# A change to a kernel

A Trainium2 kernel in Tile for eight cores. Each change is traced through the code before it is run; then its result is given, and at the end why.

## The inputs

From the reference program:

~~~python
D_MODEL = 1024
BATCH = 1
SEQ = 512
DEPTH = 2
EXPAND = 2
D_INNER = EXPAND * D_MODEL
D_POOL = D_INNER // 2
D_SB = D_INNER - D_POOL
POOL_WINDOWS = (2, 4, 8, 16)
N_POOL_GROUPS = len(POOL_WINDOWS)
POOL_GROUP = D_POOL // N_POOL_GROUPS
SB_HEAD_DIM = 64
SB_HEADS = D_SB // SB_HEAD_DIM
SB_BLOCK = 128
CONV_WIDTH = 3
D_CONV = D_INNER
D_IN_EVEN = D_POOL + 3 * D_SB + D_INNER
D_IN_ODD = 3 * D_CONV + D_INNER
N_EVEN = (DEPTH + 1) // 2
N_ODD = DEPTH // 2
EPS = 1e-6
kernel_name = "hybrid_pool_stickbreak_shortconv_adaln"
_drawn_inputs = setup_float32
def setup_float32(seed: int = 0) -> dict:
    key = jax.random.key(0)
    ks = jax.random.split(key, 16)
    f32 = jnp.float32
    D = D_MODEL
    nrm = lambda k, shp, sc: jax.random.normal(k, shp, f32) * sc
    return {
        "x": nrm(ks[0], (BATCH, SEQ, D), 1.0),
        "c": nrm(ks[1], (BATCH, D), 1.0),
        "norm_g": 1.0 + nrm(ks[2], (DEPTH, D), 0.02),
        "ada_w": nrm(ks[3], (DEPTH, D, 3 * D), 0.1 * D ** -0.5),
        "ada_b": nrm(ks[4], (DEPTH, 3 * D), 0.01),
        "even_w_in": nrm(ks[5], (N_EVEN, D, D_IN_EVEN), D ** -0.5),
        "pool_w": nrm(ks[6], (N_EVEN, N_POOL_GROUPS, POOL_GROUP, POOL_GROUP), POOL_GROUP ** -0.5),
        "pool_scale": 1.0 + nrm(ks[7], (N_EVEN, D_POOL), 0.02),
        "even_w_out": nrm(ks[8], (N_EVEN, D_INNER, D), D_INNER ** -0.5),
        "odd_w_in": nrm(ks[9], (N_ODD, D, D_IN_ODD), D ** -0.5),
        "conv_w": nrm(ks[10], (N_ODD, CONV_WIDTH, D_CONV), CONV_WIDTH ** -0.5),
        "conv_b": nrm(ks[11], (N_ODD, D_CONV), 0.01),
        "odd_w_out": nrm(ks[12], (N_ODD, D_INNER, D), D_INNER ** -0.5),
        "final_g": 1.0 + nrm(ks[13], (D,), 0.02),
    }
def setup_float32(seed=0):
    import zlib
    import numpy as np
    out = dict(_drawn_inputs(seed))
    spreads = {}
    factors = {'ada_b': 2.971, 'pool_scale': 19.607, 'conv_b': 25.831, 'final_g': 7.533}
    for name, (base, spread) in spreads.items():
        noise = np.random.default_rng([zlib.crc32(name.encode()), seed]).standard_normal(out[name].shape)
        drawn = base * np.exp(spread * noise) if base else spread * noise
        out[name] = __import__('jax').numpy.asarray(drawn.astype(out[name].dtype))
    for name, factor in factors.items():
        out[name] = (out[name] * factor).astype(out[name].dtype)
    return out
def setup_inputs():
    return {k: jnp.asarray(v).astype(jnp.bfloat16) for k, v in setup_float32(0).items()}
~~~

## The kernel

This version passes the check below.

~~~python
import numpy as np
import ml_dtypes
import concourse.bass as bass
from concourse import mybir
from concourse.libnrt import get_dma_mask_from_physical
from concourse.replica_groups import PhysicalAddress, logical_to_physical_core_id
BF = mybir.dt.bfloat16
F32 = mybir.dt.float32
A = mybir.AluOpType
F = mybir.ActivationFunctionType
G = [list(range(8))]
PAIRS = [[(0, 1), (2, 3), (4, 5), (6, 7)], [(0, 4), (1, 5), (2, 6), (3, 7)]]
EPS = 1e-6
P = 128
C8 = ("core_a", "core_b", "hbm")
def input_shard_spec():
    return {
        "c": (None, C8),
        "ada_w": (None, C8, None),
        "pool_scale": (None, C8),
        "pool_w": (None, ("core_a", "core_b"), None, "hbm"),
        "conv_w": (None, None, C8),
        "conv_b": (None, C8),
        "odd_w_out": (None, C8, None),
    }
def const_tables():
    i = np.arange(P)
    ident = np.eye(P)
    tri = np.where(i[:, None] >= i[None, :], -1.0, 0.0)
    ones = -np.ones((P, P))
    mask = np.where(i[:, None] >= i[None, :], -30000.0, 0.0)
    mean = np.full((P, P), 1.0 / 1024)
    cb = np.concatenate([ident, tri, ones, mask, mean], axis=1).astype(ml_dtypes.bfloat16)
    blk = (i[:, None] % 32 == i[None, :] % 32).astype(np.float32)
    pools = []
    for w in (2, 4, 8, 16):
        t, s = i[:, None], i[None, :]
        band = (t <= s) & (t > s - w)
        d0 = np.where(band, 1.0 / np.minimum(s + 1, w), 0.0) - np.eye(P)
        d = np.where(band, 1.0 / w, 0.0) - np.eye(P)
        s16 = np.arange(16)[None, :]
        cor = np.where((t - P) > s16 - w, 1.0 / w, 0.0)
        pools.append(np.concatenate([d0, d, cor], axis=1))
    pt = np.stack(pools).astype(ml_dtypes.bfloat16)
    return cb, blk, pt
def kernel(tc, ins, outs):
    nc = tc.nc
    x = ins["x"]
    out = outs[0]
    cb_np, blk_np, pt_np = const_tables()
    cb_d = nc.inline_tensor(cb_np, name="cb_tab")
    blk_d = nc.inline_tensor(blk_np, name="blk_tab")
    pt_d = nc.inline_tensor(pt_np, name="pt_tab")
    with tc.sbuf_pool(name="sb", bufs=1) as sb, tc.psum_pool(name="ps", bufs=4) as pp:
        def ps(name, dt=F32, tag="w"):
            return pp.tile([P, 512 if dt == F32 else 1024], dt, name=name, tag=tag)
        ada_r = [sb.tile([P, 8, n], F32, name=f"ada_r{n}") for n in (16, 32)]
        pr = [[[sb.tile([P, 8, 64], BF, name=f"pr{l}{h}{b}") for b in range(4)] for h in range(2)] for l in range(2)]
        h1_r = [sb.tile([P, 8, 256], BF, name=f"h1_r{h}") for h in range(2)]
        fin_r = [sb.tile([P, 8, 256], BF, name=f"fin_r{h}") for h in range(2)]
        bufs = [*ada_r, *[t for l in pr for h in l for t in h], *h1_r, *fin_r]
        def after(ld, inst):
            if inst is not None:
                tc.add_manual_dep(ld.ins, inst.ins.name, mybir.DependencyInfo(mybir.DependencyClass.Sync, mybir.DependencyReason.DATA), reason="pace loads")
        def dma(dst, src, eng=None, gate=None):
            after((eng or nc.sync).dma_start(out=dst, in_=src), gate)
        def load(name, shape, src, eng=None, gate=None):
            t = sb.tile(shape, BF, name=name)
            dma(t[:], src, eng, gate)
            return t
        def load_x(i, eng=None, gate=None):
            return load(f"x{i}", [P, 1024], x[0, i * P:(i + 1) * P, :], eng, gate)
        nc.scalar.preload_act_table_set("exp_and_others")
        cc_ = load("ccol", [P, 1], ins["c"][:, :].rearrange("o p -> p o"), nc.scalar)
        cb = sb.tile([P, 5 * P], BF, name="cb")
        dma(cb[:, 0:P], cb_d[:, 0:P], nc.scalar)
        ident, tri, ones, maskm, mean = (cb[:, k * P:(k + 1) * P] for k in range(5))
        xt = [load_x(0)]
        adaw = sb.tile([P, 2, 3072], BF, name="adaw")
        dma(adaw[:, 0, 0:2048], ins["ada_w"][0, :, 0:2048])
        xt.append(load_x(1))
        vec = sb.tile([73, P], BF, name="vec")
        dma(vec[0:48, :], ins["ada_b"][:, :].rearrange("l (j p) -> (l j) p", p=P), nc.scalar)
        dma(vec[48:64, :], ins["norm_g"][:, :].rearrange("l (k p) -> (l k) p", p=P), nc.scalar)
        pid = nc.sync.partition_id()
        grp = pid // 2
        w0 = ins["even_w_in"][0].rearrange("(k p) n -> p k n", p=P)
        wq = load("wq", [P, 8, P], w0[:, :, bass.ds(pid * P + 1024, P)])
        dma(vec[64:65, :], ins["pool_scale"][:, :], nc.gpsimd)
        dma(vec[65:71, :], ins["conv_w"][0].rearrange("j (i p) -> (j i) p", p=P), nc.gpsimd)
        dma(cb[:, P:], cb_d[:, P:], nc.gpsimd)
        dma(vec[71:73, :], ins["conv_b"][:, :].rearrange("o (i p) -> (o i) p", p=P), nc.gpsimd)
        th = sb.tile([P, 1], F32, name="th")
        nc.scalar.activation(th[:], cc_[:], F.Tanh, scale=0.5)
        tc1 = sb.tile([P, 1], F32, name="tc1")
        nc.vector.tensor_scalar(out=tc1[:], in0=th[:], scalar1=0.5, scalar2=0.5, op0=A.mult, op1=A.add)
        sc = sb.tile([P, 1], BF, name="sc")
        nc.vector.tensor_tensor(out=sc[:], in0=tc1[:], in1=cc_[:], op=A.mult)
        mhalf = sb.tile([P, 1], F32, name="mhalf")
        nc.vector.memset(mhalf[:], -0.5)
        onesf = sb.tile([32, P], F32, name="onesf")
        nc.vector.memset(onesf[:], 1.0)
        warm = sb.tile([P, 512], BF, name="warm")
        nc.vector.memset(warm[:], 0.0)
        wps = ps("warm")
        for _ in range(9):
            nc.tensor.matmul(wps[:], lhsT=warm[:, 0:P], rhs=warm[:], start=True, stop=True)
        for t in fin_r:
            nc.vector.memset(t[:], 0.0)
        def rsqrt(name, ms, mul):
            n = ms.shape[1]
            p = ms.shape[0]
            t = sb.tile([p, n], F32, name=name + "_t")
            nc.vector.tensor_scalar(out=t[:], in0=ms, scalar1=mul, scalar2=EPS, op0=A.mult, op1=A.add)
            r = sb.tile([p, n], F32, name=name + "_r")
            nc.gpsimd.tensor_tensor(out=r[:], in0=t[:], in1=mhalf[0:p, :].to_broadcast([p, n]), op=A.pow)
            return r
        with tc.collective(replica_groups=G, shared_outs=[b[:] for b in bufs], sems=24) as cc0, tc.manual_schedule():
            st_ = {"i": 0}
            def send(dst, src, **kw):
                s = cc0.sems[st_["i"]]
                st_["i"] += 1
                cc0.remote_dma_broadcast_einops(dst[:], src, remote_sem=s, **kw)
                cc0.wait_inc(s, 16, acquire=[dst[:]])
            def gather(dst, src):
                send(dst, src, repeat="R p f -> S p R f")
            def a2a(dst, src):
                send(dst, src, rearrange="R p (S t) -> S p R t")
            def ada_part(name, cols, dst):
                pm = ps("pm" + name)
                n = len(cols)
                for j, (l, c) in enumerate(cols):
                    nc.tensor.matmul(pm[:, j:j + 1], lhsT=adaw[:, l, c * P:(c + 1) * P], rhs=sc[:, 0:1], start=(j == 0), stop=(j == n - 1))
                m = sb.tile([P, n], F32, name="m" + name)
                i = nc.vector.tensor_copy(m[:], pm[:, 0:n])
                gather(dst, m[:])
                return i
            def ada_sum(name, dst, bias):
                n = dst.shape[2]
                t = sb.tile([P, n], F32, name="as" + name)
                nc.vector.tensor_reduce(out=t[:], in_=dst[:].rearrange("p r j -> p j r"), axis=mybir.AxisListType.X, op=A.add)
                for o, b in bias:
                    w = b.shape[1]
                    nc.vector.tensor_tensor(out=t[:, o:o + w], in0=t[:, o:o + w], in1=b, op=A.add)
                return t
            def warm_pe(n):
                for _ in range(n):
                    nc.tensor.matmul(wps[:], lhsT=warm[:, 0:P], rhs=warm[:], start=True, stop=True)
            hT = [sb.tile([P, 8, 256], BF, name=f"hT{h}") for h in range(2)]
            xns = [sb.tile([P, 1024], BF, name=f"xn{i}") for i in range(4)]
            sss = [sb.tile([P, 1], F32, name=f"ss{i}") for i in range(4)]
            rss = {}
            def stats(i):
                nc.scalar.activation(xns[i][:], xt[i][:], F.Square, accum_out=sss[i][:])
            def rstd_x(i):
                rss[i] = rsqrt(f"r0{i}", sss[i][:], 1.0 / 1024)
            def norm_x(i):
                nc.vector.tensor_scalar(out=xns[i][:], in0=xt[i][:], scalar1=rss[i][:, 0:1], scalar2=None, op0=A.mult)
            def trans_x(i, xp):
                for k in range(8):
                    nc.tensor.transpose(xp[k % 2][:, (k // 2) * 256 + (i % 2) * P:(k // 2) * 256 + (i % 2 + 1) * P], xns[i][:, k * P:(k + 1) * P], ident)
            def modulate(h, xp):
                for k in range(8):
                    src = xp[k % 2][:, (k // 2) * 256:(k // 2 + 1) * 256]
                    if k % 2 == 0:
                        nc.vector.tensor_scalar(out=hT[h][:, k, :], in0=src, scalar1=a0[:, k:k + 1], scalar2=sh0[:, k:k + 1], op0=A.mult, op1=A.add)
                    else:
                        nc.scalar.activation(hT[h][:, k, :], src, F.Identity, scale=a0[:, k:k + 1], bias=sh0[:, k:k + 1])
            stats(0)
            stats(1)
            nc.scalar.preload_act_table_set("softplus")
            xp0 = [ps(f"xp0{b}", BF) for b in range(2)]
            rstd_x(0)
            norm_x(0)
            ada_sent = ada_part("0", [(0, c) for c in range(16)], ada_r[0])
            trans_x(0, xp0)
            rstd_x(1)
            vps = ps("vps", BF)
            nc.tensor.transpose(vps[:, 0:73], vec[:, :], ident[0:73, 0:73])
            vt = sb.tile([P, 73], F32, name="vt")
            nc.vector.tensor_copy(vt[:], vps[:, 0:73])
            ab, ng = vt[:, 0:48], vt[:, 48:64]
            psc, cw, cbias = vt[:, 64:65], vt[:, 65:71], vt[:, 71:73]
            nc.vector.tensor_scalar(out=vt[:, 64:73], in0=vt[:, 64:73], scalar1=0.5, scalar2=None, op0=A.mult)
            norm_x(1)
            warm_pe(2)
            trans_x(1, xp0)
            wk = load("wk", [P, 8, P], w0[:, :, bass.ds(pid * P + 2048, P)], gate=ada_sent)
            xt.append(load_x(2))
            xt.append(load_x(3))
            wu = load("wu", [P, 8, 256], w0[:, :, bass.ds(grp * 256, 256)])
            wg = load("wg", [P, 2, P], ins["pool_w"][0, 0].rearrange("(t p) n -> p t n", p=P))
            wvu = sb.tile([P, 8, 256], BF, name="wvu")
            dma(wvu[:, :, 0:P], w0[:, :, bass.ds(pid * P + 3072, P)])
            wgp = load("wgp", [P, 8, P], w0[:, :, bass.ds(pid * P + 4096, P)])
            wgs = load("wgs", [P, 8, P], w0[:, :, bass.ds(pid * P + 5120, P)])
            dma(adaw[:, 0, 2048:3072], ins["ada_w"][0, :, 2048:3072])
            dma(adaw[:, 1, :], ins["ada_w"][1])
            pt = load("pt", [P, 272], pt_d[bass.ds(grp, 1), :, :].rearrange("o p n -> (o p) n"))
            wo0 = sb.tile([P, 2, 1024], BF, name="wo0")
            for s in range(2):
                dma(wo0[:, s, :], ins["even_w_out"][0, bass.ds(pid * P + s * 1024, P), :])
            xo = load("xo", [32, 2, 1024], x[0].rearrange("(h s) d -> s h d", h=2)[bass.ds(pid * 32, 32)])
            as0 = ada_sum("0", ada_r[0], [(0, ab[:, 0:16])])
            sh0 = as0[:, 0:8]
            a0 = sb.tile([P, 8], F32, name="a0")
            nc.vector.scalar_tensor_tensor(out=a0[:], in0=as0[:, 8:16], scalar=1.0, in1=ng[:, 0:8], op0=A.add, op1=A.mult)
            modulate(0, xp0)
            kT = sb.tile([P, 512], BF, name="kT")
            vu = sb.tile([P, 4, 256], BF, name="vu")
            qT = [None, None]
            GRP = [[[(0, 0, 256), (1, 256, 128)]],
                   [[(0, 0, 256), (1, 256, 256)], [(2, 0, 256), (3, 256, 128)]]]
            def proj0(name, w, h):
                t = ps(name)
                for k in range(8):
                    nc.tensor.matmul(t[:, 0:256], lhsT=w[:, k, :], rhs=hT[h][:, k, :], start=(k == 0), stop=(k == 7))
                return t
            def qk(h):
                pq = proj0(f"pq{h}", wq, h)
                qT[h] = sb.tile([P, 256], BF, name=f"qT{h}")
                nc.vector.tensor_scalar(out=qT[h][:], in0=pq[:, 0:256], scalar1=0.125, scalar2=None, op0=A.mult)
                pk = proj0(f"pk{h}", wk, h)
                nc.vector.tensor_copy(kT[:, h * 256:(h + 1) * 256], pk[:, 0:256])
            zps = {}
            def scores(h):
                for gi, g in enumerate(GRP[h]):
                    W = g[-1][1] + g[-1][2]
                    t = sb.tile([P, 2, W], BF, name=f"sp{h}{gi}")
                    zs = [ps(f"z{h}{gi}{hd}", tag="z") for hd in range(2)]
                    for kt, c0, wd in g:
                        for hd in range(2):
                            hp = slice(hd * 64, hd * 64 + 64)
                            nc.tensor.matmul(zs[hd][:, c0:c0 + wd], lhsT=kT[hp, kt * P:(kt + 1) * P], rhs=qT[h][hp, 256 - wd:256], start=(kt == g[0][0]), stop=(kt == g[-1][0] and kt < 2 * h), tile_position=(hd * 64, 0))
                    for hd in range(2):
                        diag = [c0 for kt, c0, wd in g if kt >= 2 * h]
                        for c0 in diag:
                            nc.tensor.matmul(zs[hd][:, c0:c0 + P], lhsT=ident, rhs=maskm, start=False, stop=(c0 == diag[-1]))
                        nc.scalar.activation(t[:, hd, :], zs[hd][:, 0:W], F.Softplus)
                        zps[h, gi, hd] = zs[hd]
                    sp[h, gi] = t
            sp = {}
            def weights(h):
                flat = [(gi, t) for gi, g in enumerate(GRP[h]) for t in g]
                res = []
                for gi, g in enumerate(GRP[h]):
                    W = g[-1][1] + g[-1][2]
                    at = sb.tile([P, 2, W], BF, name=f"at{h}{gi}")
                    for hd in range(2):
                        af = zps[h, gi, hd]
                        mms = [(0, W, tri, sp[h, gi][:, hd, 0:W])]
                        for kt, c0, wd in g:
                            for gj, (k2, c2, w2) in flat:
                                if k2 > kt:
                                    mms.append((c0 + wd - w2, w2, ones, sp[h, gj][:, hd, c2:c2 + w2]))
                        for mi, (c0, wd, lt, rh) in enumerate(mms):
                            nc.tensor.matmul(af[:, c0:c0 + wd], lhsT=lt, rhs=rh, start=False, stop=(mi == len(mms) - 1), skip_group_check=True)
                        nc.scalar.activation(at[:, hd, :], af[:, 0:W], F.Exp)
                    res.append(at)
                return res
            def attend(h, at, g2):
                po = ps(f"po{h}")
                flat = [(gi, t) for gi, g in enumerate(GRP[h]) for t in g]
                for hd in range(2):
                    for fi, (gi, (kt, c0, wd)) in enumerate(flat):
                        nc.tensor.matmul(po[hd * 64:hd * 64 + 64, 256 - wd:256], lhsT=vu[:, kt, hd * 64:hd * 64 + 64], rhs=at[gi][:, hd, c0:c0 + wd], start=(fi == 0), stop=(fi == len(flat) - 1), tile_position=(0, hd * 64))
                y = sb.tile([P, 256], BF, name=f"ysb{h}")
                nc.vector.scalar_tensor_tensor(out=y[:], in0=po[:, 0:256], scalar=0.5, in1=g2[:], op0=A.mult, op1=A.mult)
                return y
            def values(h):
                for i in range(2):
                    pv = ps(f"pv{h}{i}")
                    for k in range(8):
                        nc.tensor.matmul(pv[:, 0:256], lhsT=hT[h][:, k, i * P:(i + 1) * P], rhs=wvu[:, k, :], start=(k == 0), stop=(k == 7))
                    nc.vector.tensor_copy(vu[:, 2 * h + i, :], pv[:, 0:256])
            def silu2(name, pg):
                t = sb.tile([P, 256], BF, name="th" + name, tag="tht", bufs=3)
                nc.scalar.activation(t[:], pg[:, 0:256], F.Tanh, scale=0.5)
                g = sb.tile([P, 256], BF, name="g2" + name, tag="g2", bufs=4)
                nc.vector.scalar_tensor_tensor(out=g[:], in0=t[:], scalar=1.0, in1=pg[:, 0:256], op0=A.add, op1=A.mult)
                return g
            def pool(h, g2):
                yp = ps(f"yp{h}")
                for i in range(2):
                    st = 2 * h + i
                    dm = pt[:, 0:P] if st == 0 else pt[:, P:2 * P]
                    nc.tensor.matmul(yp[:, i * P:(i + 1) * P], lhsT=vu[:, st, P:256], rhs=dm, start=(i == 0), stop=False)
                    if st > 0:
                        nc.tensor.matmul(yp[:, i * P:i * P + 16], lhsT=vu[:, st - 1, P:256], rhs=pt[:, 256:272], start=False, stop=(i == 1))
                y = sb.tile([P, 256], BF, name=f"ypool{h}")
                nc.vector.scalar_tensor_tensor(out=y[:], in0=yp[:, 0:256], scalar=psc, in1=g2[:], op0=A.mult, op1=A.mult)
                return y
            def partial_mm(l, wo, y, s, tiles):
                for b in range(4):
                    for d in range(2):
                        dt = PAIRS[l][b][d]
                        nc.tensor.matmul(tiles[b][:, d * 256:(d + 1) * 256], lhsT=wo[:, s, dt * P:(dt + 1) * P], rhs=y[:], start=(d == 0 and s == 0), stop=(d == 1 and s == 1))
                    if s == 1:
                        yield b
            def partial_send(l, h, b, t, gate):
                inst = None
                pb = sb.tile([P, 8, 2, 32], BF, name=f"pb{l}{h}{b}", tag=f"pb{b}", bufs=2)
                for d in range(2):
                    dt = PAIRS[l][b][d]
                    dst = pb[:, :, d, :]
                    src = t[:, d * 256:(d + 1) * 256].rearrange("p (s t) -> p s t", t=32)
                    if b % 2 == 0:
                        inst = nc.vector.tensor_scalar(out=dst, in0=src, scalar1=gate[:, dt:dt + 1], scalar2=None, op0=A.mult)
                    else:
                        inst = nc.scalar.activation(dst, src, F.Identity, scale=gate[:, dt:dt + 1])
                a2a(pr[l][h][b], pb[:].rearrange("p s d t -> p (s d t)"))
                return inst
            def partial_first(l, h, wo, y):
                tiles = [ps(f"op{l}{h}{b}", tag="z") for b in range(4)]
                for _ in partial_mm(l, wo, y, 0, tiles):
                    pass
                return tiles
            def partial_second(l, h, wo, y, tiles, gate):
                inst = None
                for b in partial_mm(l, wo, y, 1, tiles):
                    inst = partial_send(l, h, b, tiles[b], gate)
                return inst
            def out_partial(l, h, wo, ys, gate):
                inst = None
                for b in range(4):
                    t = ps(f"op{l}{h}{b}")
                    for d in range(2):
                        dt = PAIRS[l][b][d]
                        for s in range(2):
                            nc.tensor.matmul(t[:, d * 256:(d + 1) * 256], lhsT=wo[:, s, dt * P:(dt + 1) * P], rhs=ys[s][:], start=(d == 0 and s == 0), stop=(d == 1 and s == 1))
                    inst = partial_send(l, h, b, t, gate)
                return inst
            hi, lo = [None, None], [None, None]
            mids = {}
            def mid_sum(h):
                S = ps(f"S{h}")
                for dt in range(8):
                    nc.tensor.matmul(S[:, dt * 32:(dt + 1) * 32], lhsT=xo[:, h, dt * P:(dt + 1) * P], rhs=ident[0:32, 0:32], start=(dt == 0), stop=False)
                for b in range(4):
                    for r in range(8):
                        nc.tensor.matmul(S[:, b * 64:(b + 1) * 64], lhsT=ident, rhs=pr[0][h][b][:, r, :], start=False, stop=(b == 3 and r == 7))
                sq = sb.tile([P, 256], BF, name=f"sq{h}")
                nc.scalar.activation(sq[:], S[:, 0:256], F.Square)
                xa = sb.tile([P, 8, 32], BF, name=f"xa{h}")
                nc.vector.tensor_tensor(out=xa[:], in0=S[:, 0:256].rearrange("p (d t) -> p d t", t=32), in1=a1[:].unsqueeze(2).to_broadcast([P, 8, 32]), op=A.mult)
                hi[h] = sb.tile([P, 256], BF, name=f"hi{h}")
                nc.scalar.copy(hi[h][:], S[:, 0:256])
                mids[h] = S, sq, xa
            def mid_norm(h):
                S, sq, xa = mids[h]
                mp = ps(f"mp{h}")
                for dt in range(8):
                    nc.tensor.matmul(mp[0:32, 0:1], lhsT=sq[:, dt * 32:(dt + 1) * 32], rhs=mean[:, 0:1], start=(dt == 0), stop=(dt == 7))
                rt = rsqrt(f"r1{h}", mp[0:32, 0:1], 1.0)
                dg = sb.tile([32, 32], F32, name=f"dg{h}")
                nc.vector.tensor_scalar(out=dg[:], in0=ident[0:32, 0:32], scalar1=rt[:, 0:1], scalar2=None, op0=A.mult)
                mids[h] = S, xa, dg
            def mid_send(h):
                S, xa, dg = mids[h]
                rb = ps(f"rb{h}")
                nc.tensor.matmul(rb[:, 0:32], lhsT=onesf[:], rhs=dg[:], start=True, stop=True)
                r = rb[:, 0:32]
                hm = sb.tile([P, 8, 32], BF, name=f"hm{h}")
                nc.vector.tensor_tensor(out=hm[:], in0=xa[:], in1=r.unsqueeze(1).to_broadcast([P, 8, 32]), op=A.mult)
                nc.vector.tensor_tensor(out=hm[:], in0=hm[:], in1=sh1.unsqueeze(2).to_broadcast([P, 8, 32]), op=A.add)
                gather(h1_r[h], hm[:].rearrange("p a t -> p (a t)"))
                lo[h] = sb.tile([P, 256], BF, name=f"lo{h}")
                nc.vector.tensor_tensor(out=lo[h][:], in0=S[:, 0:256], in1=hi[h][:], op=A.subtract)
            cu = [sb.tile([P, 2 + 512], BF, name=f"cu{i}") for i in range(2)]
            for i in range(2):
                nc.vector.memset(cu[i][:, 0:2], 0.0)
            def proj1(name, w, i, h):
                t = ps(name)
                for k in range(8):
                    nc.tensor.matmul(t[:, 0:256], lhsT=w[:, k, i * P:(i + 1) * P], rhs=h1_r[h][:, :, k * 32:(k + 1) * 32], start=(k == 0), stop=(k == 7))
                return t
            def layer1(h, i, hooks=()):
                def run(k):
                    if k < len(hooks) and hooks[k]:
                        hooks[k]()
                n = f"{h}{i}"
                pc = proj1("pc" + n, wgc, i, h)
                gc = sb.tile([P, 256], BF, name="gc" + n, tag="gc", bufs=2)
                nc.scalar.copy(gc[:], pc[:, 0:256])
                run(0)
                pu_ = proj1("pu1" + n, w1u, i, h)
                o = 2 + h * 256
                nc.vector.tensor_tensor(out=cu[i][:, o:o + 256], in0=pu_[:, 0:256], in1=gc[:], op=A.mult)
                t0 = sb.tile([P, 256], BF, name="t0" + n, tag="t0", bufs=2)
                t1 = sb.tile([P, 256], F32, name="t1" + n, tag="t1", bufs=2)
                t2 = sb.tile([P, 256], BF, name="t2" + n, tag="t2", bufs=2)
                nc.vector.tensor_scalar(out=t0[:], in0=cu[i][:, o:o + 256], scalar1=cw[:, 4 + i:5 + i], scalar2=cbias[:, i:i + 1], op0=A.mult, op1=A.add)
                nc.vector.scalar_tensor_tensor(out=t1[:], in0=cu[i][:, o - 1:o + 255], scalar=cw[:, 2 + i:3 + i], in1=t0[:], op0=A.mult, op1=A.add)
                nc.vector.scalar_tensor_tensor(out=t2[:], in0=cu[i][:, o - 2:o + 254], scalar=cw[:, i:i + 1], in1=t1[:], op0=A.mult, op1=A.add)
                run(1)
                g = silu2("1" + n, proj1("pg1" + n, wgt, i, h))
                cs = sb.tile([P, 256], BF, name="cs" + n, tag="cs", bufs=2)
                nc.vector.tensor_tensor(out=cs[:], in0=t2[:], in1=g[:], op=A.mult)
                run(2)
                pb = proj1("pb1" + n, wgb, i, h)
                y = sb.tile([P, 256], BF, name="y1" + n)
                nc.vector.tensor_tensor(out=y[:], in0=pb[:, 0:256], in1=cs[:], op=A.mult)
                return y
            fos = {}
            def to_root(h, fo):
                sem = cc0.sems[st_["i"]]
                st_["i"] += 1
                for arm in tc.SwitchCoreId([mybir.EngineType.Pool]):
                    rank = arm.logical % 8
                    phys = [logical_to_physical_core_id(arm.logical - rank + r, arm.node_id_4) for r in range(8)]
                    root = PhysicalAddress.from_phys(phys[0], node_id=arm.node_id_4)
                    masks = [get_dma_mask_from_physical(p_, phys[0]) for p_ in phys]
                    cc0.remote_dma(fin_r[h][:, rank, :], fo[:], remote_sem=sem, pid=root.pnc, routing_id=root.rid, dma_engine_mask=masks[rank])
                    if rank == 0:
                        cc0.wait_inc(sem, sum(m.bit_count() for m in masks), acquire=[fin_r[h][:]])
            def fin(h):
                S = ps(f"T{h}")
                srcs = [hi[h][:, dt * 32:(dt + 1) * 32] for dt in range(8)] + [lo[h][:, dt * 32:(dt + 1) * 32] for dt in range(8)]
                dts = list(range(8)) * 2
                for b in (0, 1, 2, 3):
                    for r in range(8):
                        for d in range(2):
                            srcs.append(pr[1][h][b][:, r, d * 32:(d + 1) * 32])
                            dts.append(PAIRS[1][b][d])
                n = len(srcs)
                last = {dt // 2: i for i, dt in enumerate(dts)}
                first = {}
                for i, dt in enumerate(dts):
                    first.setdefault(dt // 2, i)
                for ki, (s, dt) in enumerate(zip(srcs, dts)):
                    q, j = dt // 2, dt % 2
                    nc.tensor.matmul(S[q * 32:(q + 1) * 32, j * P:(j + 1) * P], lhsT=s, rhs=ident, start=(first[q] == ki), stop=(last[q] == ki), tile_position=(0, q * 32))
                s1 = sb.tile([P, 1], F32, name=f"s1{h}")
                junk = sb.tile([P, 256], BF, name=f"junk{h}")
                nc.scalar.activation(junk[:], S[:, 0:256], F.Square, accum_out=s1[:])
                xf = sb.tile([P, 256], F32, name=f"xf{h}")
                nc.vector.tensor_tensor(out=xf[:], in0=S[:, 0:256], in1=fg[:], op=A.mult)
                fos[h] = s1, xf
            def fin_norm(h):
                s1, xf = fos[h]
                mp = ps(f"mq{h}")
                nc.tensor.matmul(mp[:, 0:1], lhsT=blk[:], rhs=s1[:], start=True, stop=True)
                r = rsqrt(f"r2{h}", mp[:, 0:1], 1.0 / 1024)
                fo = sb.tile([P, 256], BF, name=f"fo{h}")
                nc.vector.tensor_scalar(out=fo[:], in0=xf[:], scalar1=r[:, 0:1], scalar2=None, op0=A.mult)
                to_root(h, fo)
            def store(h):
                for q in range(4):
                    dst = out[0, h * 256:(h + 1) * 256, q * 256:(q + 1) * 256].rearrange("(r t) f -> t r f", t=32)
                    (nc.sync, nc.scalar)[q % 2 if h else 0].dma_start(out=dst, in_=fin_r[h][q * 32:(q + 1) * 32, :, :])
            qk(0)
            stats(2)
            stats(3)
            rstd_x(2)
            scores(0)
            nc.scalar.preload_act_table_set("exp_and_others")
            norm_x(2)
            rstd_x(3)
            wut = [sb.tile([P, 1024], BF, name=f"wut{t}") for t in range(2)]
            for t in range(2):
                pu = ps(f"pu{t}", BF)
                for k in range(8):
                    nc.tensor.transpose(pu[:, k * P:(k + 1) * P], wu[:, k, t * P:(t + 1) * P], ident)
                nc.vector.tensor_copy(wut[t][:], pu[:])
            norm_x(3)
            at0 = weights(0)
            xp1 = [ps(f"xp1{b}", BF) for b in range(2)]
            trans_x(2, xp1)
            trans_x(3, xp1)
            modulate(1, xp1)
            for b in range(2):
                pw = ps(f"pw{b}")
                for k4 in range(4):
                    k = b * 4 + k4
                    for t in range(2):
                        nc.tensor.matmul(pw[:, k4 * P:(k4 + 1) * P], lhsT=wut[t][:, k * P:(k + 1) * P], rhs=wg[:, t, :], start=(t == 0), stop=(t == 1))
                nc.vector.tensor_copy(wvu[:, b * 4:(b + 1) * 4, P:2 * P], pw[:].rearrange("p (k n) -> p k n", k=4))
            values(0)
            ada_part("1", [(0, c) for c in range(16, 24)] + [(1, c) for c in range(24)], ada_r[1])
            gpa = proj0("gpa", wgp, 0)
            g2p = silu2("p0", gpa)
            gsa = proj0("gsa", wgs, 0)
            g2s = silu2("s0", gsa)
            nc.scalar.preload_act_table_set("softplus")
            y_s = attend(0, at0, g2s)
            y_p = pool(0, g2p)
            qk(1)
            scores(1)
            as1 = ada_sum("1", ada_r[1], [(0, ab[:, 16:24]), (8, ab[:, 24:48])])
            sh1 = as1[:, 8:16]
            gate0 = sb.tile([P, 8], F32, name="gate0")
            nc.vector.tensor_scalar(out=gate0[:], in0=as1[:, 0:8], scalar1=1.0, scalar2=None, op0=A.add)
            gate1 = sb.tile([P, 8], F32, name="gate1")
            nc.vector.tensor_scalar(out=gate1[:], in0=as1[:, 24:32], scalar1=1.0, scalar2=None, op0=A.add)
            a1 = sb.tile([P, 8], F32, name="a1")
            nc.vector.scalar_tensor_tensor(out=a1[:], in0=as1[:, 16:24], scalar=1.0, in1=ng[:, 8:16], op0=A.add, op1=A.mult)
            o0a = out_partial(0, 0, wo0, [y_p, y_s], gate0)
            nc.scalar.preload_act_table_set("exp_and_others")
            w1s = ins["odd_w_in"][0].rearrange("(k p) n -> p k n", p=P)
            w1 = [None] * 4
            for m in (1, 2, 3, 0):
                w1[m] = load(f"w1_{m}", [P, 8, 256], w1s[:, :, bass.ds(pid * 256 + m * 2048, 256)], gate=o0a if m == 1 else None)
            wgb, wgc, w1u, wgt = w1
            values(1)
            gpb = proj0("gpb", wgp, 1)
            g2p = silu2("p1", gpb)
            mid_sum(0)
            gsb = proj0("gsb", wgs, 1)
            g2s = silu2("s1", gsb)
            mid_norm(0)
            y_p = pool(1, g2p)
            at1 = weights(1)
            mid_send(0)
            y_s = attend(1, at1, g2s)
            o0b = out_partial(0, 1, wo0, [y_p, y_s], gate0)
            wo1 = load("wo1", [P, 2, 1024], ins["odd_w_out"][0].rearrange("(s p) n -> p s n", p=P), gate=o0b)
            fg = sb.tile([P, 256], BF, name="fg")
            for q in range(4):
                dma(fg[q * 32:(q + 1) * 32, :], ins["final_g"][q * 256:(q + 1) * 256].partition_broadcast(32))
            blk = sb.tile([P, P], F32, name="blk")
            dma(blk[:], blk_d[:, :])
            def fin0():
                fin(0)
            ya = [layer1(0, 0, [None, lambda: mid_sum(1), lambda: mid_norm(1)])]
            tl = []
            def early():
                mid_send(1)
                tl.extend(partial_first(1, 0, wo1, ya[0]))
            ya.append(layer1(0, 1, [early]))
            yb = [layer1(1, 0, [lambda: partial_second(1, 0, wo1, ya[1], tl, gate1)])]
            tb = []
            def firstb():
                fin(0)
                tb.extend(partial_first(1, 1, wo1, yb[0]))
            yb.append(layer1(1, 1, [firstb, None, lambda: fin_norm(0)]))
            partial_second(1, 1, wo1, yb[1], tb, gate1)
            store(0)
            fin(1)
            fin_norm(1)
            store(1)
~~~

## The check

Each version is built for the chip and then run in the instruction-level simulator with its race detector on. The run must end, and the outputs must be finite and agree with the reference within bounds. A version can fail by a data race, a semaphore race, a deadlock, NaN or inf, wrong values, a read of memory that it has not written, or a refusal by the build. The simulator fills memory that was never written with NaN and refuses most reads of bytes that still belong to an earlier tile. Tile gives a tile its slot at its first write; tiles of one tag take their slots in the order in which the code first writes them, while other ready work may be reordered; a deadlock over slots is found when the kernel is built.

## Change 1, to the kernel above

~~~diff
--- before.py
+++ after.py
@@ -82,20 +82,17 @@
         vec = sb.tile([73, P], BF, name="vec")
         dma(vec[0:48, :], ins["ada_b"][:, :].rearrange("l (j p) -> (l j) p", p=P), nc.scalar)
         dma(vec[48:64, :], ins["norm_g"][:, :].rearrange("l (k p) -> (l k) p", p=P), nc.scalar)
+        dma(vec[64:65, :], ins["pool_scale"][:, :], nc.scalar)
+        dma(vec[65:71, :], ins["conv_w"][0].rearrange("j (i p) -> (j i) p", p=P), nc.scalar)
+        dma(vec[71:73, :], ins["conv_b"][:, :].rearrange("o (i p) -> (o i) p", p=P), nc.scalar)
         pid = nc.sync.partition_id()
         grp = pid // 2
         w0 = ins["even_w_in"][0].rearrange("(k p) n -> p k n", p=P)
         wq = load("wq", [P, 8, P], w0[:, :, bass.ds(pid * P + 1024, P)])
-        dma(vec[64:65, :], ins["pool_scale"][:, :], nc.gpsimd)
-        dma(vec[65:71, :], ins["conv_w"][0].rearrange("j (i p) -> (j i) p", p=P), nc.gpsimd)
-        dma(cb[:, P:], cb_d[:, P:], nc.gpsimd)
-        dma(vec[71:73, :], ins["conv_b"][:, :].rearrange("o (i p) -> (o i) p", p=P), nc.gpsimd)
+        dma(cb[:, P:], cb_d[:, P:])
         th = sb.tile([P, 1], F32, name="th")
-        nc.scalar.activation(th[:], cc_[:], F.Tanh, scale=0.5)
         tc1 = sb.tile([P, 1], F32, name="tc1")
-        nc.vector.tensor_scalar(out=tc1[:], in0=th[:], scalar1=0.5, scalar2=0.5, op0=A.mult, op1=A.add)
         sc = sb.tile([P, 1], BF, name="sc")
-        nc.vector.tensor_tensor(out=sc[:], in0=tc1[:], in1=cc_[:], op=A.mult)
         mhalf = sb.tile([P, 1], F32, name="mhalf")
         nc.vector.memset(mhalf[:], -0.5)
         onesf = sb.tile([32, P], F32, name="onesf")
@@ -105,8 +102,6 @@
         wps = ps("warm")
         for _ in range(9):
             nc.tensor.matmul(wps[:], lhsT=warm[:, 0:P], rhs=warm[:], start=True, stop=True)
-        for t in fin_r:
-            nc.vector.memset(t[:], 0.0)
         def rsqrt(name, ms, mul):
             n = ms.shape[1]
             p = ms.shape[0]
@@ -148,12 +143,19 @@
                     nc.tensor.matmul(wps[:], lhsT=warm[:, 0:P], rhs=warm[:], start=True, stop=True)
             hT = [sb.tile([P, 8, 256], BF, name=f"hT{h}") for h in range(2)]
             xns = [sb.tile([P, 1024], BF, name=f"xn{i}") for i in range(4)]
-            sss = [sb.tile([P, 1], F32, name=f"ss{i}") for i in range(4)]
+            sss = [sb.tile([P, 2], F32, name=f"ss{i}") for i in range(4)]
             rss = {}
             def stats(i):
-                nc.scalar.activation(xns[i][:], xt[i][:], F.Square, accum_out=sss[i][:])
+                xi, xo_, ss = xt[i], xns[i], sss[i]
+                nc.scalar.activation(xo_[:, 0:512], xi[:, 0:512], F.Square, scale=1.0 / 32, accum_out=ss[:, 0:1])
+                nc.vector.scalar_tensor_tensor(out=xo_[:, 512:], in0=xi[:, 512:], scalar=1.0 / 1024, in1=xi[:, 512:], op0=A.mult, op1=A.mult, accum_out=ss[:, 1:2])
             def rstd_x(i):
-                rss[i] = rsqrt(f"r0{i}", sss[i][:], 1.0 / 1024)
+                ss = sss[i]
+                t = sb.tile([P, 1], F32, name=f"rt{i}")
+                nc.vector.tensor_scalar(out=t[:], in0=ss[:, 0:1], scalar1=ss[:, 1:2], scalar2=EPS, op0=A.add, op1=A.add)
+                r = sb.tile([P, 1], F32, name=f"rx{i}")
+                nc.gpsimd.tensor_tensor(out=r[:], in0=t[:], in1=mhalf[:], op=A.pow)
+                rss[i] = r
             def norm_x(i):
                 nc.vector.tensor_scalar(out=xns[i][:], in0=xt[i][:], scalar1=rss[i][:, 0:1], scalar2=None, op0=A.mult)
             def trans_x(i, xp):
@@ -167,13 +169,16 @@
                     else:
                         nc.scalar.activation(hT[h][:, k, :], src, F.Identity, scale=a0[:, k:k + 1], bias=sh0[:, k:k + 1])
             stats(0)
-            stats(1)
-            nc.scalar.preload_act_table_set("softplus")
+            rstd_x(0)
+            nc.scalar.activation(th[:], cc_[:], F.Tanh, scale=0.5)
+            nc.vector.tensor_scalar(out=tc1[:], in0=th[:], scalar1=0.5, scalar2=0.5, op0=A.mult, op1=A.add)
+            nc.vector.tensor_tensor(out=sc[:], in0=tc1[:], in1=cc_[:], op=A.mult)
             xp0 = [ps(f"xp0{b}", BF) for b in range(2)]
-            rstd_x(0)
             norm_x(0)
             ada_sent = ada_part("0", [(0, c) for c in range(16)], ada_r[0])
             trans_x(0, xp0)
+            stats(1)
+            nc.scalar.preload_act_table_set("softplus")
             rstd_x(1)
             vps = ps("vps", BF)
             nc.tensor.transpose(vps[:, 0:73], vec[:, :], ident[0:73, 0:73])
@@ -187,12 +192,12 @@
             trans_x(1, xp0)
             wk = load("wk", [P, 8, P], w0[:, :, bass.ds(pid * P + 2048, P)], gate=ada_sent)
             xt.append(load_x(2))
+            wgp = load("wgp", [P, 8, P], w0[:, :, bass.ds(pid * P + 4096, P)])
             xt.append(load_x(3))
             wu = load("wu", [P, 8, 256], w0[:, :, bass.ds(grp * 256, 256)])
             wg = load("wg", [P, 2, P], ins["pool_w"][0, 0].rearrange("(t p) n -> p t n", p=P))
             wvu = sb.tile([P, 8, 256], BF, name="wvu")
             dma(wvu[:, :, 0:P], w0[:, :, bass.ds(pid * P + 3072, P)])
-            wgp = load("wgp", [P, 8, P], w0[:, :, bass.ds(pid * P + 4096, P)])
             wgs = load("wgs", [P, 8, P], w0[:, :, bass.ds(pid * P + 5120, P)])
             dma(adaw[:, 0, 2048:3072], ins["ada_w"][0, :, 2048:3072])
             dma(adaw[:, 1, :], ins["ada_w"][1])
@@ -291,7 +296,7 @@
                 nc.vector.scalar_tensor_tensor(out=y[:], in0=yp[:, 0:256], scalar=psc, in1=g2[:], op0=A.mult, op1=A.mult)
                 return y
             def partial_mm(l, wo, y, s, tiles):
-                for b in range(4):
+                for b in (0, 2, 1, 3):
                     for d in range(2):
                         dt = PAIRS[l][b][d]
                         nc.tensor.matmul(tiles[b][:, d * 256:(d + 1) * 256], lhsT=wo[:, s, dt * P:(dt + 1) * P], rhs=y[:], start=(d == 0 and s == 0), stop=(d == 1 and s == 1))
@@ -304,7 +309,7 @@
                     dt = PAIRS[l][b][d]
                     dst = pb[:, :, d, :]
                     src = t[:, d * 256:(d + 1) * 256].rearrange("p (s t) -> p s t", t=32)
-                    if b % 2 == 0:
+                    if b in ((0, 1) if l else (0, 2)):
                         inst = nc.vector.tensor_scalar(out=dst, in0=src, scalar1=gate[:, dt:dt + 1], scalar2=None, op0=A.mult)
                     else:
                         inst = nc.scalar.activation(dst, src, F.Identity, scale=gate[:, dt:dt + 1])
@@ -417,9 +422,10 @@
                 S = ps(f"T{h}")
                 srcs = [hi[h][:, dt * 32:(dt + 1) * 32] for dt in range(8)] + [lo[h][:, dt * 32:(dt + 1) * 32] for dt in range(8)]
                 dts = list(range(8)) * 2
-                for b in (0, 1, 2, 3):
+                for b2 in (0, 1):
                     for r in range(8):
-                        for d in range(2):
+                        for d in range(4):
+                            b, d = 2 * (d % 2) + b2, d // 2
                             srcs.append(pr[1][h][b][:, r, d * 32:(d + 1) * 32])
                             dts.append(PAIRS[1][b][d])
                 n = len(srcs)
@@ -450,11 +456,14 @@
                     (nc.sync, nc.scalar)[q % 2 if h else 0].dma_start(out=dst, in_=fin_r[h][q * 32:(q + 1) * 32, :, :])
             qk(0)
             stats(2)
-            stats(3)
             rstd_x(2)
+            gpa = proj0("gpa", wgp, 0)
+            gpc = sb.tile([P, 256], BF, name="gpc")
+            nc.vector.tensor_copy(gpc[:], gpa[:, 0:256])
             scores(0)
             nc.scalar.preload_act_table_set("exp_and_others")
             norm_x(2)
+            stats(3)
             rstd_x(3)
             wut = [sb.tile([P, 1024], BF, name=f"wut{t}") for t in range(2)]
             for t in range(2):
@@ -464,6 +473,7 @@
                 nc.vector.tensor_copy(wut[t][:], pu[:])
             norm_x(3)
             at0 = weights(0)
+            g2p = silu2("p0", gpc)
             xp1 = [ps(f"xp1{b}", BF) for b in range(2)]
             trans_x(2, xp1)
             trans_x(3, xp1)
@@ -475,16 +485,14 @@
                     for t in range(2):
                         nc.tensor.matmul(pw[:, k4 * P:(k4 + 1) * P], lhsT=wut[t][:, k * P:(k + 1) * P], rhs=wg[:, t, :], start=(t == 0), stop=(t == 1))
                 nc.vector.tensor_copy(wvu[:, b * 4:(b + 1) * 4, P:2 * P], pw[:].rearrange("p (k n) -> p k n", k=4))
+            qk(1)
             values(0)
             ada_part("1", [(0, c) for c in range(16, 24)] + [(1, c) for c in range(24)], ada_r[1])
-            gpa = proj0("gpa", wgp, 0)
-            g2p = silu2("p0", gpa)
             gsa = proj0("gsa", wgs, 0)
             g2s = silu2("s0", gsa)
             nc.scalar.preload_act_table_set("softplus")
             y_s = attend(0, at0, g2s)
             y_p = pool(0, g2p)
-            qk(1)
             scores(1)
             as1 = ada_sum("1", ada_r[1], [(0, ab[:, 16:24]), (8, ab[:, 24:48])])
             sh1 = as1[:, 8:16]
@@ -532,8 +540,9 @@
             def firstb():
                 fin(0)
                 tb.extend(partial_first(1, 1, wo1, yb[0]))
-            yb.append(layer1(1, 1, [firstb, None, lambda: fin_norm(0)]))
+            yb.append(layer1(1, 1, [firstb]))
             partial_second(1, 1, wo1, yb[1], tb, gate1)
+            fin_norm(0)
             store(0)
             fin(1)
             fin_norm(1)
~~~

### Trace

1. Hunks in order.
   - `vec` rows 64:73 load on `nc.scalar`; `cb[:, P:]` loads on the sync queue. The `th`, `tc1`, `sc` instructions leave this spot.
   - The loop `for t in fin_r: nc.vector.memset(t[:], 0.0)` is removed.
   - `sss` becomes [P, 2]; `stats` is split over ScalarE and VectorE; `rstd_x` is rewritten with `rt{i}`, `rx{i}`.
   - The prologue is reordered: `rstd_x(0)`, then `th`/`tc1`/`sc`, with `stats(1)` after `trans_x(0)`.
   - The `wgp` load moves between x2 and x3.
   - `partial_mm` visits b as 0, 2, 1, 3; `partial_send` chooses its engine by `(0, 1) if l else (0, 2)`.
   - `fin` visits partials in a new order.
   - `gpa` and a new `gpc` come before `scores(0)`; `stats(3)` and `silu2("p0", gpc)` move; `qk(1)` moves before `values(0)`.
   - `fin_norm(0)` moves after `partial_second(1, 1, ...)`.

2. Loads. Rows 64, 65:71 and 71:73 are still filled before `nc.tensor.transpose(vps[:, 0:73], vec[:, :], ...)`, and together with 0:64 they cover all 73. `cb[:, P:]` supplies tri, ones, maskm and mean, first used in `scores(0)`. Its sync DMA precedes `wk`, the first load gated on `ada_sent`. The gating copy needs `adaw` and `sc` only, so no cycle arises.

3. Is `sc` written before `ada_part("0", ...)` reads it? `th`, `tc1`, `sc` are now issued after `rstd_x(0)` and before `ada_part`. `cc_` was loaded first. Tanh shares `exp_and_others` with the active preload. Closed.

4. `stats(0)`: ScalarE writes `xo_[:, 0:512]` and `ss[:, 0:1]`; VectorE writes columns 512:1024 and `ss[:, 1:2]`. The byte ranges are disjoint. (x/32)² equals x²/1024, and the other half is x·(1/1024)·x, so the two columns sum to the mean square, provided the VectorE accumulator adds; the printed lines do not show its reduction. `rstd_x` adds column 1 and EPS, then takes pow -0.5 on GpSimd from SBUF operands. Both VectorE tensor inputs start at partition 0, so the quadrant hang does not arise. `norm_x` overwrites `xns` afterwards, a tracked write-after-write.

5. Loads against uses: `stats(1)` uses `xt[1]`, appended in the preamble; `stats(2)` and `stats(3)` come after both appends. `wgp` is bound before `proj0("gpa", wgp, 0)`, and `hT[0]` is complete through `modulate(0, xp0)`.

6. PSUM tag "w", 4 slots, in first-write order: wps, pm0, xp00, xp01, vps, pq0, pk0, gpa, pu0, pu1, xp10, xp11, pw0, pw1, pq1, pk1, pv00. vps waits for pm0, whose copy is already issued. pq0 waits for wps, last written by `warm_pe(2)` before it. pk0 and gpa wait for earlier tiles whose readers are already issued. gpa is drained by the copy into `gpc`, so it holds no slot through `weights(0)`. `gpc` is [P, 256], so `pg[:, 0:256]` fits. No cycle.

7. Does `qk(1)` before `values(0)` touch something still needed? It writes `kT[:, 256:512]` and `qT[1]`; `scores(0)` reads only tiles 0 and 1 of kT. `modulate(1, xp1)` precedes it. Clear.

8. `partial_mm`, l = 1: `partial_first` writes z tiles in order 0, 2, 1, 3, and `partial_second` finishes each in the same order. Both write halves [0:256] and [256:512], with start only at d = 0, s = 0, so the later half overwrites on cleared bits. All four tiles are drained by `partial_send` before `tb` claims slots. Semaphore indices advance identically on all cores. Count: 2 ada + 16 pr + 2 h1 + 2 fin = 22, under 24.

9. `fin` order: for b2 = 0, d = 0..3 gives (b, d) = (0,0), (2,0), (0,1), (2,1); for b2 = 1 it gives (1,0), (3,0), (1,1), (3,1). The right side of `b, d = 2 * (d % 2) + b2, d // 2` is evaluated with the old d. Each pair appears once per r: 16 + 64 = 80 sources, as before. `first` and `last` are recomputed per quadrant. `first` comes from the `hi` terms at even dt, and each quadrant has its own bits, which the Trainium skill's PSUM page supports by giving zero regions per bank and quadrant.

10. `fin_norm(0)` now follows the `partial_second(1, 1, ...)` sends; `s1` and `xf` for h = 0 are single-purpose names and remain live. `to_root` takes the next semaphore index uniformly. `store(0)` follows it. No wait is dropped.

11. Who writes `fin_r` before `store` reads it? `to_root` calls `cc0.remote_dma(fin_r[h][:, rank, :], fo[:], ..., pid=root.pnc, ...)`: every sender targets the root only, one rank slice each, [P, 256]. On rank 0 eight slices fill [P, 8, 256], and `if rank == 0: cc0.wait_inc(...)` acquires them. On ranks 1 to 7 nothing arrives.
    `store(h)` is not under any rank test: all eight cores run `dma_start(out=dst, in_=fin_r[h][q * 32:(q + 1) * 32, :, :])` for q = 0..3. Before the change those cores read the memset zeros.

12. Does another line cover those bytes? `fin_r` appears in its allocation, in `bufs` for `shared_outs`, in `to_root` and in `store`. The sharing names the buffer but the printed lines show no fill, and each `fin_r` tile has its own name in a `bufs=1` pool. On ranks 1 to 7, all 8 × 256 × 2 = 4096 bytes per partition of each half stay unwritten, so the simulator's NaN fill is copied by the stores into those cores' `out`. How the check treats `out` on non-root cores is not printed. The zeros there could not have matched the reference, so values are evidently compared on the root alone; whether finiteness is tested elsewhere or during the DMA is open.

13. Weighing. The root's path holds in every traced place; the accumulator reduction in step 4 is a minor doubt. The unfilled `fin_r` on seven cores is certain on every schedule, and its stores carry NaN at the end of the run. The most likely outcome is a failure by non-finite data reaching an output, with a refused read of unwritten memory as the close alternative. A pass remains possible if only the root's data is examined.

Verdict before the run: it produces NaN or inf (chance of passing: 37 in 100).

### Result

The version read memory that it had not written, or went out of bounds.

~~~text
concourse.bass_interp.WorkerFailure: Worker process crashed during simulation: 2 (exit code 1), 4 (exit code 1), 5 (exit code 1), 6 (exit code 1), 7 (exit code 1), 8 (exit code 1)
Worker 2 raised RuntimeError: Attempt to read data for sbuf tensor fin_r0_120 (id: 26) accessed memory that's uninitialized
(The other workers' errors are in this exception's `raised`, and on stderr.)
~~~

## Trying a fix

Steps 11 and 12 found this: the message's `fin_r0_120` is `fin_r[0]`, read unwritten in worker 2 by `store(0)`. Deleting the `for t in fin_r` memset loop set it off. Restoring the loop before the collective initializes `fin_r[1]` too.

~~~diff
--- before.py
+++ after.py
@@ -103,4 +103,6 @@
         for _ in range(9):
             nc.tensor.matmul(wps[:], lhsT=warm[:, 0:P], rhs=warm[:], start=True, stop=True)
+        for t in fin_r:
+            nc.vector.memset(t[:], 0.0)
         def rsqrt(name, ms, mul):
             n = ms.shape[1]
~~~

Both halves are zeroed on every core before the collective opens, at the place where the passing kernel did it, so all eight cores store written bytes and the root's slices still land later. No tile, slot or semaphore is added. What remains is a fault hidden by the early stop, such as wrong values from the split statistics or a race in the reordered partials; the trace found none. Chance of passing: 88 in 100.

The patched version passed the check.

The pass confirms that the deleted loop was the fault and that the rest of the change holds in the simulator; the patched version was not run on a chip. The patch cures the unwritten read, and cores other than the root store zeros as before. It gives up only the removal of the two memsets. A rank test around the body of `store` is another place to mend, but was not tried.

## Why change 1 failed

The deciding rule is the simulator's, from the message: a `dma_start` that reads uninitialised SBUF, as `store` does here, is an error. Before the change the vector memset protected the reads that `store` makes on ranks 1 to 7. On a chip (not run) the store would likely copy leftover bytes on those cores only. Zeros passed there, so that output is evidently not compared with the reference.

The trace in hindsight. Step 11 decided it. Step 12 went wrong at "the simulator's NaN fill is copied by the stores": the read itself was refused. Step 13 repeats this in "its stores carry NaN at the end of the run" and in "The most likely outcome is a failure by non-finite data reaching an output", and so does the verdict "it produces NaN or inf"; the refused read was ranked only as the alternative. Step 13's "A pass remains possible if only the root's data is examined" is false as well: the refused read ends the run whichever core's output is compared. Step 12's open question, whether finiteness is tested elsewhere or during the DMA, is not answered by the runs. Step 4's doubt about the VectorE accumulator is settled in the simulator: the patched version keeps that code and passed. Step 12's guess that only root values are compared fits the zeros that passed.

To carry over. When a change removes a clear of a buffer that remote cores fill, list for each rank who writes it and who reads it. A store run on all ranks still needs initialised bytes where only the root receives data.
